# A change to a kernel

A Trainium2 kernel in raw Bass. Each change is traced through the code before it is run; then its result is given, and at the end why.

## The inputs

From the reference program:

~~~python
D_MODEL = 1024
BATCH = 1
SEQ = 512
DEPTH = 1
DEC_BATCH = 1
DEC_SEQ = 1024
PAST_LEN = 128
HEAD_DIM = 64
H_A = 8
KV_A = 2
G_A = H_A // KV_A
H_B = 8
KV_B = 2
G_B = H_B // KV_B
D_A = H_A * HEAD_DIM
D_B = H_B * HEAD_DIM
D_MIX = D_A + D_B
IN_COLS = (H_A + 2 * KV_A + H_B + 2 * KV_B) * HEAD_DIM
WINDOW = 128
BLOCK = 128
KSPAN = BLOCK + 2 * WINDOW
NUM_BUCKETS = 32
MAX_DISTANCE = 128
GRID_W = 64
ROPE_THETA = 10000.0
AX_PAIRS = HEAD_DIM // 4
N_EXPERTS = 16
CAPACITY_FACTOR = 2
D_EXPERT = 512
D_PLE = 256
EPS = 1e-6
NEG = -1e30
kernel_name = "hymba_hybrid_encoder_ec_moe"
_drawn_inputs = setup_inputs
def setup_inputs(seed: int = 0) -> dict:
    key = jax.random.key(seed)
    ks = jax.random.split(key, 24)
    f = jnp.float32
    def nrm(k, shape, scale):
        return jax.random.normal(k, shape, f) * scale
    def gain(k, shape):
        return 1.0 + 0.02 * jax.random.normal(k, shape, f)
    return {
        "x_prompt": nrm(ks[0], (BATCH, SEQ, D_MODEL), 1.0),
        "x_sample": nrm(ks[1], (DEC_BATCH, DEC_SEQ, D_MODEL), 1.0),
        "p_prompt": nrm(ks[2], (DEPTH, BATCH, SEQ, D_PLE), 1.0),
        "p_sample": nrm(ks[3], (DEPTH, DEC_BATCH, DEC_SEQ, D_PLE), 1.0),
        "g_attn": gain(ks[4], (DEPTH, D_MODEL)),
        "w_in": nrm(ks[5], (DEPTH, D_MODEL, IN_COLS), D_MODEL ** -0.5),
        "sink_a": nrm(ks[6], (DEPTH, H_A), 0.5),
        "rel_bias": nrm(ks[7], (NUM_BUCKETS, H_A), 0.5),
        "gq_b": gain(ks[8], (DEPTH, HEAD_DIM)),
        "gk_b": gain(ks[9], (DEPTH, HEAD_DIM)),
        "g_out_a": gain(ks[10], (DEPTH, D_A)),
        "g_out_b": gain(ks[11], (DEPTH, D_B)),
        "w_out": nrm(ks[12], (DEPTH, D_MIX, D_MODEL), D_MIX ** -0.5),
        "g_ffn": gain(ks[13], (DEPTH, D_MODEL)),
        "w_router": nrm(ks[14], (DEPTH, D_MODEL, N_EXPERTS), D_MODEL ** -0.5),
        "w_gate": nrm(ks[15], (DEPTH, N_EXPERTS, D_MODEL, D_EXPERT), D_MODEL ** -0.5),
        "w_up": nrm(ks[16], (DEPTH, N_EXPERTS, D_MODEL, D_EXPERT), D_MODEL ** -0.5),
        "w_down": nrm(ks[17], (DEPTH, N_EXPERTS, D_EXPERT, D_MODEL), D_EXPERT ** -0.5),
        "g_ple": gain(ks[18], (DEPTH, D_MODEL)),
        "w_ple_gate": nrm(ks[19], (DEPTH, D_MODEL, D_MODEL), D_MODEL ** -0.5),
        "w_ple_proj": nrm(ks[20], (DEPTH, D_PLE, D_MODEL), D_PLE ** -0.5),
        "g_final": gain(ks[21], (D_MODEL,)),
    }
def setup_inputs(seed=0):
    import zlib
    import numpy as np
    out = dict(_drawn_inputs(seed))
    spreads = {}
    factors = {'sink_a': 8.0,
     'gq_b': 4.538,
     'gk_b': 4.208,
     'g_out_a': 4.457,
     'g_out_b': 4.335,
     'g_ffn': 4.518,
     'g_ple': 8.0,
     'g_final': 2.746}
    for name, (base, spread) in spreads.items():
        noise = np.random.default_rng([zlib.crc32(name.encode()), seed]).standard_normal(out[name].shape)
        drawn = base * np.exp(spread * noise) if base else spread * noise
        out[name] = __import__('jax').numpy.asarray(drawn.astype(out[name].dtype))
    for name, factor in factors.items():
        out[name] = (out[name] * factor).astype(out[name].dtype)
    return out
~~~

## The kernel

This version passes the check below. Parts that the changes do not touch are left out, as marked.

~~~python
from contextlib import ExitStack
import numpy as np
import concourse.bass as bass
from concourse import mybir
F32 = mybir.dt.float32
F32R = mybir.dt.float32r
U32 = mybir.dt.uint32
ALU = mybir.AluOpType
ACT = mybir.ActivationFunctionType
AX = mybir.AxisListType
P = 128
T_SAMPLE, T_PROMPT = 1024, 512
TOKENS = T_SAMPLE + T_PROMPT
TILES = TOKENS // P
SAMPLE_TILES = T_SAMPLE // P
D = 1024
KC = D // P
HD = 64
HEADS = 8
KV = 2
# ... lines 21 to 23 left out
BANK = 512
# ... lines 25 to 29 left out
EXPERTS = 16
D_EXPERT = 512
D_PLE = 256
PROMPT_ROW = 32
EPS = 1e-6
GRID_W = 64
ROPE_THETA = 10000.0
class Arena:
    def __init__(self, nc, ctx, stage, kept=None):
        self.nc, self.ctx, self.stage = nc, ctx, stage
        self.held, self.kept, self.before = [], kept, None
        if kept is None:
            ctx.callback(self.give_back)
    def sb(self, name, shape, dt=F32):
        return self.ctx.enter_context(self.nc.sbuf_tensor(f"{self.stage}_{name}", shape, dt))
    def sb_both(self, name, shape):
        self.sb(f"{name}_space", shape)
        at = self.nc.sbuf_base - 4 * int(np.prod(shape[1:]))
        return [self.nc.alloc_sbuf_tensor_at(f"{self.stage}_{name}{kind}", shape, dt, offset=at)
                for kind, dt in (("", F32), ("_r", F32R))]
    def ps(self, name, shape, dt=F32):
        return self.ctx.enter_context(self.nc.psum_tensor(f"{self.stage}_{name}", shape, dt))
    def sem(self, name):
        self.held.append(self.nc.alloc_semaphore(f"{self.stage}_{name}"))
        return self.held[-1]
# ... lines 55 to 57 left out
        self.kept.before = self
# ... lines 59 to 64 left out
    def __init__(self, kept):
        self.f32, self.r = kept.sb("ident", [P, P]), kept.sb("ident_r", [P, P], F32R)
        self.cleared, self.ready = kept.sem("ident_cleared"), kept.sem("ident_ready")
# ... lines 68 to 75 left out
    def __init__(self, a, name, chunks, cols, ring, hi=None, lo=None):
        self.chunks, self.cols, self.ring = chunks, cols, ring
        self.raw = a.sb(f"{name}_raw", [P, ring, cols])
        self.hi = a.sb(f"{name}_hi", [P, chunks, cols], F32R) if hi is None else hi
        self.lo = a.sb(f"{name}_lo", [P, chunks, cols], F32R) if lo is None else lo
        self.landed = a.sems(f"{name}_landed", ring)
        self.hi_made, self.lo_made = a.sem(f"{name}_hi_made"), a.sem(f"{name}_lo_made")
# ... lines 83 to 95 left out
FC = D_EXPERT // P
UNIT = FC * BANK
RAW = 6
def expert_unit(w_gate, w_up, w_down, e, j):
    w, row = ((w_gate, w_up)[j % 2], e) if j < 4 else (w_down, e - 1)
    part = j // 2 if j < 4 else j - 4
# ... lines 102 to 106 left out
    def __init__(self, a):
        self.table, self.hot = a.sb("table", [BUCKETS, HEADS]), a.sb("hot", [BUCKETS, REL])
        self.outside, self.rows = a.sb("outside", [HEADS, REL]), a.sb("rows", [HEADS, REL])
        self.p_rows = a.ps("p_rows", [HEADS, REL])
        self.landed, self.looked, self.added, self.stored = (
            a.sem(n) for n in ("bias_landed", "bias_looked", "bias_added", "bias_stored"))
# ... lines 113 to 126 left out
def project_inputs(nc, kept, unit, x, w_in, g_attn, gqk, rope, rel_bias, hot, outside, qT_d, kT_d, v_d, rel_d, ahead):
    RING = 3
    with ExitStack() as ctx:
        a = Arena(nc, ctx, "proj", kept)
        ident, ident_r = unit.f32, unit.r
        sb, sem, sems = a.sb, a.sem, a.sems
# ... lines 133 to 149 left out
        v_sb = sb("v", [P, 2, 2 * KV * HD])
# ... lines 151 to 171 left out
        xT_made, h_hi_made, h_lo_made, mm_done = sem("xT_made"), sem("h_hi_made"), sem("h_lo_made"), sem("mm_done")
        act_step, dve_step, pool_step = sem("act_step"), sem("dve_step"), sem("pool_step")
        qk_round, qk_copied = sem("qk_round"), sem("qk_copied")
        sp_turn = sem("sp_turn")
        q_stored, k_stored, v_stored = ahead.q_stored, ahead.k_stored, ahead.v_stored
        a.begin()
        block = ctx.enter_context(nc.Block())
        A_SQ, A_V, A_KA_HI, A_Q_HI, A_QB_HI, A_KB_HI, A_STEPS = 1, 2, 3, 4, 5, 6, 6
# ... lines 180 to 187 left out
        def _(sp):
# ... lines 189 to 199 left out
            sp.dma_start(gqk_all[:].rearrange("p a d -> p (a d)"), gqk.partition_broadcast(P)).then_inc(gqk_landed, 16)
            for k in range(3, KC):
# ... lines 202 to 216 stand in the diff
                sp.wait_ge(normed, t - 1)
                sp.sem_inc(sp_turn, 1)
                sp.dma_start(x_sb[:, s, :], x[bass.ds(row, P), :]).then_inc(x_landed[s], 16)
# ... lines 220 to 237 left out
        def _(pool):
# ... lines 239 to 496 left out
class AttentionAhead:
    def __init__(self, nc, held, rel_d, sink, g_mix, qT_d, kT_d, v_d):
        self.nc, self.rel_d, self.sink, self.g_mix = nc, rel_d, sink, g_mix
        self.qT_d, self.kT_d, self.v_d = qT_d, kT_d, v_d
# ... lines 501 to 507 left out
        self.stored = [held.sem(f"stored{g}") for g in "ab"]
# ... lines 509 to 513 left out
        self.q_stored, self.k_stored, self.v_stored = (
            held.sem("q_stored"), held.sem("k_stored"), held.sems("v_stored", 2))
        self.first_landed = {0: held.sem("sample_first_landed"), SAMPLE_TILES: held.sem("prompt_first_landed")}
    def place(self, name, shape, dt=F32):
        self.low -= 4 * int(np.prod(shape[1:]))
        return self.nc.alloc_sbuf_tensor_at(f"ahead_{name}", shape, dt, offset=self.low)
    def reserve(self, ctx):
        ctx.enter_context(self.nc.sbuf_tensor("ahead", [P, (self.nc.sbuf_top - self.low) // 4], F32, side="right"))
# ... lines 522 to 533 left out
        row, landed = tile0 * P, self.first_landed[tile0]
# ... lines 535 to 543 left out
def attend(nc, kept, unit, stage, tile0, n, qT_d, kT_d, v_d, ahead, mixed_d, w_next=None, out_w=None):
# ... lines 545 to 547 left out
    with ExitStack() as ctx:
        a = Arena(nc, ctx, stage, kept)
        ident, ident_r = unit.f32, unit.r
        sb, sem, sems = a.sb, a.sem, a.sems
# ... lines 552 to 589 left out
        t_done = sem("t_done")
        t_out = sems("t_out", 2)
        sp_turn, dve_turn = sem("sp_turn"), sem("dve_turn")
        A, B = 0, 1
# ... lines 594 to 601 left out
        stored = ahead.stored
# ... lines 603 to 620 left out
        def run(engine, tile, begun=False):
            if not begun:
                tile(0, 0, True, False)
            with engine.Fori(0, (n - 2) // 2) as m:
                tile(m * 2 + 1, 1, False, False)
                tile(m * 2 + 2, 0, False, False)
            tile(n - 1, 1, False, True)
# ... lines 628 to 662 left out
            def step(i, s, last=False):
                load(i + 1, 1 - s, False, last)
                store(i - 1, A)
                store(i - 1, B)
# ... lines 667 to 687 left out
            def root(i, g):
                pool.wait_ge(meaned[g], i + 1)
                pool.tensor_tensor(rinv[g][:], mean[g][:], nhalf[:], ALU.pow).then_inc(rooted[g], 1)
# ... lines 691 to 879 left out
            def rows(i, g):
                dve.wait_ge(o_turned[g], i + 1)
                dve.wait_ge(share_made[g], i + 1)
                dve.tensor_tensor(o[g][:].rearrange("p (k g) d -> p g k d", k=KV),
                                  p_ot[:].rearrange("p g (k d) -> p g k d", k=KV),
                                  share[g][:].rearrange("p (k g) -> p g k", k=KV).unsqueeze(3)
                                  .broadcast_to([P, GROUP, KV, HD]), ALU.mult).then_inc(o_made[g], 1)
# ... lines 887 to 947 left out
            normalise(n - 1, B)
# ... lines 949 to 960 stand in the diff
        ident, ident_r = unit.f32, unit.r
        sb, sem, sems = a.sb, a.sem, a.sems
        w_hi, w_lo = out_parts(out_w)
        ple = sb("ple", [P, 2, D])
# ... lines 965 to 969 left out
        x1, (h_sb, h_r) = sb("x1", [P, 2, D]), a.sb_both("h", [P, 2, D])
        sq = sb("sq", [P, D], mybir.dt.bfloat16)
# ... lines 972 to 989 stand in the diff
         logits_made, ntop_made, exp_made, share_made, aff_made, affT_made, affT_out) = (sem(n) for n in (
             "mT_made", "m_hi_made", "m_lo_made", "mm_done", "x1_made", "squared", "meaned", "rooted", "h_made",
             "hT_made", "hT_out", "logits_made", "ntop_made", "exp_made", "share_made", "aff_made", "affT_made",
# ... lines 993 to 1002 stand in the diff
        def run(engine, step, last):
            for t in range(1, 4):
                step(t, t % 2)
            with engine.Fori(2, last // 2) as i:
                for k in range(2):
                    step(i * 2 + k, k)
        def inside(t):
            return not isinstance(t, int) or 0 <= t < N
        def later(t, n):
# ... lines 1012 to 1017 stand in the diff
                return slice(t * P, (t + 1) * P) if isinstance(t, int) else bass.ds(sp.snap(t * P), P)
            def load(t, s):
                at = rows(t)
                if later(t, 2):
                    sp.wait_ge(mT_made, t - 1)
                    sp.sem_inc(sp_turn, 1)
                sp.dma_start(m_sb[:, s, :], mixed_d[at, :]).then_inc(m_landed[s], 16)
# ... lines 1025 to 1028 left out
            def store(t, s):
                at = rows(t)
                sp.wait_ge(x1_made, t + 1)
                sp.sem_inc(sp_turn, 1)
                sp.dma_start(acc_d[at, :], x1[:, s, :]).then_inc(x1_stored[s], 16)
                sp.wait_ge(h_made, t + 1)
                sp.sem_inc(sp_turn, 1)
                sp.dma_start(h_d[at, :], h_sb[:, s, :]).then_inc(h_stored[s], 16)
            def step(t, s):
                if inside(t + 1):
                    load(t + 1, 1 - s)
# ... lines 1040 to 1055 stand in the diff
                step(t, t % 2)
            with sp.Fori(2, N // 2 - 1) as i:
                for k in range(2):
                    step(i * 2 + k, k)
# ... lines 1060 to 1066 stand in the diff
                    sp.dma_start(raw_slots(ring)[:, n], expert_unit(*experts_w, n // 4, n % 4)).then_inc(
# ... lines 1068 to 1079 stand in the diff
            def root(t, s):
                pool.wait_ge(squared, t + 1)
# ... lines 1082 to 1097 stand in the diff
                act.wait_ge(mT_made, t + 1)
                if later(t, 2):
                    act.wait_ge(mm_done, (t - 1) * 2)
                act.activation(m_hi[:, s, :, :], p_mT[:], ACT.Copy).then_inc(m_hi_made, 1)
# ... lines 1102 to 1112 left out
            def softmax(t):
                act.wait_ge(ntop_made, t + 1)
                act.activation(e_r[:], p_r, ACT.Exp, bias=ntop[:], accum_out=total[:]).then_inc(
                    exp_made, 1)
            def step(t, s):
                if inside(t):
                    high(t, s)
                if inside(t - 2):
                    copy_hT(t - 2)
                if inside(t - 1):
# ... lines 1123 to 1160 stand in the diff
                dve.wait_ge(m_hi_made, t + 1)
                dve.tensor_tensor(m_lo[:, s, :, :], p_mT[:], m_hi[:, s, :, :].bitcast(F32),
                                  ALU.subtract).then_inc(m_lo_made, 1)
            def add_x(t, s):
                dve.wait_ge(mm_done, t * 2 + 2)
                dve.wait_ge(x_landed[s], before(t, s) + 16)
                if later(t, 2):
                    dve.wait_ge(x1_stored[s], before(t, s))
                dve.tensor_tensor(x1[:, s, :], p_out[:], x_sb[:, s, :], ALU.add).then_inc(x1_made, 1)
            def norm(t, s):
# ... lines 1171 to 1173 left out
                dve.scalar_tensor_tensor(out=h_sb[:, s, :], in0=x1[:, s, :], scalar=rinv[:, s, :], in1=g_all[:],
                                         op0=ALU.mult, op1=ALU.mult).then_inc(h_made, 1)
            def top(t):
                dve.wait_ge(logits_made, t + 1)
                dve.tensor_reduce(ntop[:], p_r, AX.X, ALU.max, negate=True).then_inc(ntop_made, 1)
            def affinity(t):
                dve.wait_ge(exp_made, t + 1)
                dve.reciprocal(share[:], total[:]).then_inc(share_made, 1)
                dve.wait_ge(share_made, t + 1)
# ... lines 1183 to 1257 stand in the diff
                pe.wait_ge(m_landed[s], before(t, s) + 16)
                if later(t, 1):
                    pe.wait_ge(m_lo_made, t)
                for k in range(KC):
                    mm = pe.transpose(p_mT[:, k, :].bitcast(F32R), m_r[:, s, k * P:(k + 1) * P], ident_r[:])
                mm.then_inc(mT_made, 1)
            def product(t, s, c):
# ... lines 1265 to 1268 left out
                cols = slice(c * BANK, (c + 1) * BANK)
                for k in range(KC):
                    for n, (m, ww) in enumerate(((m_hi, w_hi), (m_hi, w_lo), (m_lo, w_hi))):
                        mm = pe.matmul(p_out[:, cols], m[:, s, k, :], ww[:, k, cols],
# ... lines 1273 to 1281 left out
            def logits(t):
# ... lines 1283 to 1288 left out
                for k in range(KC):
                    mm = pe.matmul(p_r, hT[:, k, :], w_r[:, k, :], start=(k == 0),
# ... lines 1291 to 1297 left out
            def step(t, s):
# ... lines 1299 to 1305 left out
                    turn_h(t - 2, s)
                if inside(t - 1):
# ... lines 1308 to 1359 stand in the diff
        self.x = ring[:, 0:self.X * D].rearrange("p (s d) -> p s d", d=D)
        self.g = kept.sb("g_ple", [P, D])
        self.x_landed, self.g_landed = kept.sems("tail_x_landed", self.X), kept.sem("g_ple_landed")
        self.sample_added, self.prompt_added = kept.sem("sample_added"), kept.sem("prompt_added")
    def load_gain(self, sp, g_ple):
# ... lines 1365 to 1371 stand in the diff
    SPLIT, PER = 3, 6
    UNITS = PER * E
    PG_UNITS = KC * D // UNIT
    X_ROUNDS, H_ROUNDS = 3, 2
    ROUNDS = X_ROUNDS + H_ROUNDS
    with ExitStack() as ctx:
        a = Arena(nc, ctx, "moe", kept)
# ... lines 1379 to 1388 stand in the diff
        (hid_s, hid_s_r), (hid_r, hid_r_r) = a.sb_both("hid_s", [S, D_EXPERT]), a.sb_both("hid_r", [R, D_EXPERT])
        hT_hi, hT_lo, hT_r = sb("hT_hi", [P, FC, S], F32R), sb("hT_lo", [P, FC, S], F32R), sb("hT_r", [P, FC, R])
        p_g, p_u, p_gu = a.ps("p_g", [S, BANK]), a.ps("p_u", [S, BANK]), a.ps("p_gu", [P, BANK])
        p_y, p_yr = a.ps("p_y", [S, 2, BANK]), a.ps("p_yr", [P, BANK])
        p_t = a.ps("p_t", [P, 2, BANK])
# ... lines 1394 to 1400 stand in the diff
        silu_made, mul_made = sem("silu_made"), sem("mul_made")
# ... lines 1402 to 1420 left out
        def later(e, n):
            return not is_int(e) or e >= n
        def x_round(e):
            return 0 if is_int(e) and e == 0 else e * ROUNDS - H_ROUNDS
# ... lines 1425 to 1436 left out
        def _(sp):
            def step(e):
                for j, n, at in units(e):
                    if is_int(n) and n < RAW:
                        continue
                    src = expert_unit(w_gate, w_up, w_down, e if is_int(e) else sp.snap(e), j)
                    sp.wait_ge(pair_done, (n - RAW) // 2 + 1 if is_int(n) else
                               first_pair(e) + j // 2 - RAW // 2 + 1)
                    sp.sem_inc(sp_turn, 1)
                    sp.dma_start(raw[:, at % RAW], src).then_inc(raw_landed[at % RAW], 16)
# ... lines 1447 to 1453 left out
            for m in range(PG_UNITS):
                n = UNITS + m
                sp.wait_ge(pair_done, (n - RAW) // 2 + 1)
                sp.dma_start(raw[:, n % RAW].rearrange("p a c -> p (a c)").rearrange("p (k c) -> p k c", c=D),
                             w_pg.rearrange("(k p) c -> p k c", p=P)[:, 2 * m:2 * m + 2, :]).then_inc(
# ... lines 1459 to 1462 left out
            for t in range(following.X):
                following.load(sp, acc_d, t)
# ... lines 1465 to 1476 stand in the diff
                    if e:
                        pool.wait_ge(added, 16 * e)
# ... lines 1479 to 1485 stand in the diff
                    gather(e + 3)
# ... lines 1487 to 1497 left out
        def _(act):
# ... lines 1499 to 1502 left out
            def split(e, t):
                n, at = to_split(e, t)
# ... lines 1505 to 1720 left out
        ident, ident_r = unit.f32, unit.r
        sb, sem, sems = a.sb, a.sem, a.sems
# ... lines 1723 to 1735 left out
        normed, T_made, hi_made, lo_made, mm_done, gated, scaled, x3_made, y_made = (
            sem(n) for n in ("normed", "T_made", "hi_made", "lo_made", "mm_done", "gated", "scaled", "x3_made",
                             "y_made"))
# ... lines 1739 to 1741 left out
        N = TILES
# ... lines 1743 to 1772 left out
            def root(t, way, s):
                pool.wait_ge(squared[way], t + 1)
                pool.tensor_tensor(mean[:, way, s:s + 1], ss[:, way, s:s + 1], eps[:], ALU.add).then_inc(meaned[way], 1)
                pool.wait_ge(meaned[way], t + 1)
                pool.tensor_tensor(rinv[:, way, s:s + 1], mean[:, way, s:s + 1], nhalf[:], ALU.pow).then_inc(
                    rooted[way], 1)
# ... lines 1779 to 1815 left out
            def step(t):
                if t < N:
                    high(t)
                if t >= 1:
                    sigmoid(t - 1)
                    square_out(t - 1)
                if t + 2 < N:
                    square(t + 2)
# ... lines 1824 to 1899 left out
def encoder_layer(nc, i, y):
# ... lines 1901 to 1904 left out
    v_d = scratch("v_d", (TOKENS, 2 * KV * HD))
    rel_d = scratch("rel_d", (P, HEADS, REL + P))
    mixed_d = scratch("mixed_d", (TOKENS, D))
    acc_d = scratch("acc_d", (TOKENS, D))
    h_d = scratch("h_d", (TOKENS, D))
    ple_d = scratch("ple_d", (TOKENS, D))
    with ExitStack() as ctx:
        kept = Arena(nc, ctx, "kept")
        unit = Identity(kept)
        gates, slots = kept.sb("gates", [P, PROMPT_ROW + EXPERTS]), kept.sb("slots", [P, PROMPT_ROW + EXPERTS], U32)
        raw_landed, ple_stored = kept.sems("raw_landed", RAW), kept.sems("ple_stored", 2)
        experts_w = i["w_gate"], i["w_up"], i["w_down"]
        ahead = AttentionAhead(nc, kept, rel_d, i["sink_a"], i["g_mix"], qT_d, kT_d, v_d)
        project_inputs(nc, kept, unit, i["x"], i["w_in"], i["g_attn"], i["gqk"], i["rope"], i["rel_bias"], i["hot"],
                       i["outside"], qT_d, kT_d, v_d, rel_d, ahead)
        with ExitStack() as both:
            ahead.reserve(both)
            attend(nc, kept, unit, "sample", 0, SAMPLE_TILES, qT_d, kT_d, v_d, ahead, mixed_d)
            here = nc.sbuf_base
            out_w = kept.sb("out_w", [P, 2 * KC * D], F32R)
            ring = nc.alloc_sbuf_tensor_at("ring", [P, 2 * KC * D], F32, offset=here)
# ... lines 1926 to 1936 stand in the diff
    rel = np.arange(-(2 * P - 1), 2 * P + 1)
# ... lines 1938 to 1947 left out
def rope_rows():
    pos = np.arange(T_SAMPLE)
    freqs = np.float32(ROPE_THETA) ** (-np.arange(HD // 4, dtype=np.float32) / np.float32(HD // 4))
    row, col = (pos // GRID_W).astype(np.float32), (pos % GRID_W).astype(np.float32)
# ... lines 1952 to 1954 left out
    rows = np.concatenate([cos, sin], axis=1).astype(np.float32)
    return np.concatenate([rows, rows[:T_PROMPT]])
def kernel(**inputs):
# ... lines 1958 to 1962 left out
    at = np.cumsum([0, a_q, a_kv, a_kv, a_q, a_kv, a_kv])
    qa, ka, va, qb, kb, vb = (w[:, at[n]:at[n + 1]] for n in range(6))
# ... lines 1965 to 1977 stand in the diff
    for name in ("w_gate", "w_up"):
        w = arrays[name].reshape(EXPERTS, 2, FC, P, D_EXPERT)
        arrays[name] = np.ascontiguousarray(w.transpose(0, 1, 3, 2, 4)).reshape(EXPERTS, 2, P, UNIT)
# ... lines 1981 to 1989 left out
~~~

## The check

Each version is built for the chip and then run in the instruction-level simulator with its race detector on. The run must end, and the outputs must be finite and agree with the reference within bounds. A version can fail by a data race, a semaphore race, a deadlock, NaN or inf, wrong values, a read of memory that it has not written, or a refusal by the build. The simulator fills memory that was never written with NaN and refuses most reads of bytes that still belong to an earlier tile.

## Change 1, to the kernel above

~~~diff
--- before.py
+++ after.py
@@ -202,15 +202,15 @@
                 load_w(k)
             def store(t, s):
                 row = sp.snap(t * P)
+                sp.wait_ge(act_step, t * A_STEPS + A_V)
+                sp.sem_inc(sp_turn, 1)
+                sp.dma_start(v_d[bass.ds(row, P), :], v_sb[:, s, :]).then_inc(v_stored[s], 16)
                 sp.wait_ge(qk_copied, t * 6 + 4)
                 sp.sem_inc(sp_turn, 1)
                 sp.dma_start(qT_d[bass.ds(row, P), :], qT[:].bitcast(F32).rearrange("p h q -> p (h q)")).then_inc(q_stored, 16)
                 sp.wait_ge(qk_copied, t * 6 + 6)
                 sp.sem_inc(sp_turn, 1)
                 sp.dma_start(kT_d[:, :, bass.ds(row, P)], kT[:].bitcast(F32)).then_inc(k_stored, 16)
-                sp.wait_ge(act_step, t * A_STEPS + A_V)
-                sp.sem_inc(sp_turn, 1)
-                sp.dma_start(v_d[bass.ds(row, P), :], v_sb[:, s, :]).then_inc(v_stored[s], 16)
             def load(t, s):
                 row = sp.snap(t * P)
                 sp.wait_ge(squared, t - 1)
@@ -949,12 +949,24 @@
 def out_parts(out_w):
     parts = out_w[:].rearrange("p (a k c) -> p a k c", a=2, k=KC)
     return parts[:, 0], parts[:, 1]
-def mix_and_route(nc, kept, unit, x, mixed_d, out_w, ring, g_ffn, w_router, p, w_pp, acc_d, h_d, ple_d, gates, slots,
-                  experts_w, raw_landed, stored, ple_stored):
+class ExpertRows:
+    def __init__(self, kept, h_d, slots, ring, ring_r):
+        self.h_d, self.slots, self.prompt_rows = h_d, slots, 2 * T_PROMPT // EXPERTS
+        self.rows, self.rows_r = (part[:, RAW * UNIT:].rearrange("p (a d) -> p a d", d=D) for part in (ring, ring_r))
+        self.xs_landed, self.xr_landed = kept.sem("xs_landed"), kept.sem("xr_landed")
+    def gather_sample(self, pool, e):
+        pool.indirect_dma_start(out=self.rows[:, 0, :], out_offset=None, in_=self.h_d, in_offset=bass.IndirectOffsetOnAxis(
+            ap=self.slots[:, e:e + 1], axis=0)).then_inc(self.xs_landed, 16)
+    def gather_prompt(self, pool, e):
+        n = self.prompt_rows
+        pool.indirect_dma_start(out=self.rows[0:n, 1, :], out_offset=None, in_=self.h_d, in_offset=bass.IndirectOffsetOnAxis(
+            ap=self.slots[0:n, PROMPT_ROW + e:PROMPT_ROW + e + 1], axis=0)).then_inc(self.xr_landed, 16)
+def mix_and_route(nc, kept, unit, x, mixed_d, out_w, ring, g_ffn, w_router, pT, w_pp, acc_d, h_d, ple_d, gates, slots,
+                  experts_w, raw_landed, expert_rows, stored, ple_stored):
     CAP, HALF = 2 * T_SAMPLE // EXPERTS, 2 * T_PROMPT // EXPERTS
-    ROWS = PROMPT_ROW + EXPERTS
-    ROUNDS = CAP // 8
-    ALONE = ROUNDS - HALF // 8
+    LIST_ROWS = 3 * 32 + EXPERTS
+    S_HALF, P_HALF = T_SAMPLE // 2, T_PROMPT // 2
+    AHEAD = 4
     PC = D_PLE // P
     with ExitStack() as ctx:
         a = Arena(nc, ctx, "mix", kept)
@@ -972,18 +984,20 @@
         ss, mean, rinv = sb("ss", [P, 2, 1]), sb("mean", [P, 2, 1]), sb("rinv", [P, 2, 1])
         ntop, e_r, total, share = sb("ntop", [P, 1]), sb("e_r", [P, EXPERTS]), sb("total", [P, 1]), sb("share", [P, 1])
         aff = sb("aff", [P, EXPERTS])
-        work = sb("work", [ROWS, 2, T_SAMPLE])
-        best, at, at_f = sb("best", [ROWS, CAP]), sb("at", [ROWS, CAP], U32), sb("at_f", [ROWS, CAP])
+        work = sb("work", [LIST_ROWS, 2, S_HALF])
+        best, at = sb("best", [LIST_ROWS, CAP]), sb("at", [LIST_ROWS, CAP], U32)
+        value, place = sb("value", [LIST_ROWS, CAP]), sb("place", [LIST_ROWS, CAP])
+        first_wins, place_of, delta = (sb(n, [P, EXPERTS]) for n in ("first_wins", "place_of", "delta"))
         w_p = Weights(a, "w_p", PC, D, PC)
-        p_sb, p_sb_r = a.sb_both("p", [P, TILES, D_PLE])
-        pT = sb("pT", [P, 2, PC, P])
-        pT_hi, pT_lo = sb("pT_hi", [P, 2, PC, P], F32R), sb("pT_lo", [P, 2, PC, P], F32R)
+        pT_sb = sb("pT", [P, TILES, PC, P])
+        pT_hi, pT_lo = sb("pT_hi", [P, AHEAD, PC, P], F32R), sb("pT_lo", [P, AHEAD, PC, P], F32R)
         hT = sb("hT", [P, KC, P])
         p_big = a.ps("p_big", [P, 2, D])
         p_out, p_mT = p_big[:, 0, :], p_big[:, 1, :].rearrange("p (k q) -> p k q", k=KC)
         p_hT = a.ps("p_hT", [P, KC, P])
-        p_small, p_pT = a.ps("p_small", [P, BANK]), a.ps("p_pT", [P, 2, PC * P])
-        p_r, p_aff, p_slots = p_small[:, 0:EXPERTS], p_small[0:EXPERTS, P:2 * P], p_small[:, 2 * P:2 * P + 2 * ROWS]
+        p_small = a.ps("p_small", [P, BANK])
+        p_r, p_aff = p_small[:, 0:EXPERTS], p_small[0:EXPERTS, P:2 * P]
+        p_list = a.ps("p_list", [P, 4, P])
         consts, g_landed = sem("consts"), sem("g_landed")
         m_landed, x_landed, sp_turn = sems("m_landed", 2), sems("x_landed", 2), sem("sp_turn")
         (mT_made, m_hi_made, m_lo_made, mm_done, x1_made, squared, meaned, rooted, h_made, hT_made, hT_out,
@@ -993,10 +1007,10 @@
              "affT_out"))
         x1_stored, h_stored = sems("x1_stored", 2), sems("h_stored", 2)
         blank, found, indexed, struck = sem("blank"), sem("found"), sem("indexed"), sem("struck")
-        counted, moved, turned, handed = sem("counted"), sem("moved"), sem("turned"), sem("handed")
+        listed, turned, merged, handed = sem("listed"), sem("turned"), sem("merged"), sem("handed")
         p_landed = sem("p_landed")
-        pT_made, pT_out, pT_hi_made, pT_lo_made, ple_done, ple_out = (
-            sem(n) for n in ("pT_made", "pT_out", "pT_hi_made", "pT_lo_made", "ple_done", "ple_out"))
+        pT_hi_made, pT_lo_made, ple_done, ple_out = (
+            sem(n) for n in ("pT_hi_made", "pT_lo_made", "ple_done", "ple_out"))
         a.begin()
         block = ctx.enter_context(nc.Block())
         N = TILES
@@ -1012,6 +1026,11 @@
             return not isinstance(t, int) or t >= n
         def before(t, s):
             return (t - s) * 8
+        def ple_slot(t):
+            return (t + 1) % 2
+        SEARCHES = ((0, EXPERTS, S_HALF, CAP), (32, EXPERTS, S_HALF, CAP), (64, 32 + EXPERTS, P_HALF, HALF))
+        ROUNDS = [size // 8 for _, _, _, size in SEARCHES]
+        OPS = [3 * n - 1 for n in ROUNDS]
         @block.sync
         def _(sp):
             def rows(t):
@@ -1040,16 +1059,14 @@
                 if inside(t - 1):
                     store(t - 1, 1 - s)
             def store_ple(t, s):
-                at = rows(t)
                 sp.wait_ge(ple_out, t + 1)
-                sp.sem_inc(sp_turn, 1)
-                sp.dma_start(ple_d[at, :], ple[:, s, :]).then_inc(ple_stored[s], 16)
+                sp.dma_start(ple_d[t * P:(t + 1) * P, :], ple[:, s, :]).then_inc(ple_stored[s], 16)
             load(0, 0)
             sp.dma_start(g_all[:], g_ffn.partition_broadcast(P)).then_inc(g_landed, 16)
             sp.dma_start(w_r[:], w_router.rearrange("(k p) e -> p k e", p=P)).then_inc(g_landed, 16)
             load(1, 1)
             w_p.load(sp, w_pp, 0, PC)
-            sp.dma_start(p_sb[:], p.rearrange("(t p) c -> p t c", p=P)).then_inc(p_landed, 16)
+            sp.dma_start(pT_sb[:].rearrange("p t k q -> p (t k q)"), pT).then_inc(p_landed, 16)
             for done in stored:
                 sp.wait_ge(done, 16 * N + 16)
             for t in range(1, 4):
@@ -1060,7 +1077,7 @@
             for t in range(N - 2, N + 1):
                 step(t, t % 2)
             for t in range(N):
-                store_ple(t, t % 2)
+                store_ple(t, ple_slot(t))
                 if t % 2:
                     n = t // 2
                     sp.wait_ge(mm_done, 2 * N)
@@ -1068,12 +1085,9 @@
                         raw_landed[n], 16)
             for s in range(2):
                 sp.wait_ge(x1_stored[s], 8 * N)
-                sp.wait_ge(h_stored[s], 8 * N)
         @block.gpsimd
         def _(pool):
             pool.memset(work[:], -1.0).then_inc(blank, 1)
-            pool.memset(best[:], 0.0).then_inc(blank, 1)
-            pool.memset(at[:], 0).then_inc(blank, 1)
             pool.memset(nhalf[:], -0.5).then_inc(consts, 1)
             pool.memset(eps[:], EPS).then_inc(consts, 1)
             pool.wait_ge(consts, 2)
@@ -1082,16 +1096,28 @@
                 pool.tensor_tensor(mean[:, s, :], ss[:, s, :], eps[:], ALU.add).then_inc(meaned, 1)
                 pool.wait_ge(meaned, t + 1)
                 pool.tensor_tensor(rinv[:, s, :], mean[:, s, :], nhalf[:], ALU.pow).then_inc(rooted, 1)
-            def low_p(t, s):
+            def low_p(t):
                 pool.wait_ge(pT_hi_made, t + 1)
-                pool.tensor_tensor(pT_lo[:, s], pT[:, s], pT_hi[:, s].bitcast(F32), ALU.subtract).then_inc(
-                    pT_lo_made, 1)
-            with pool.Fori(0, N // 2) as i:
+                if t >= AHEAD:
+                    pool.wait_ge(ple_done, t - AHEAD + 1)
+                pool.tensor_tensor(pT_lo[:, t % AHEAD], pT_sb[:, t], pT_hi[:, t % AHEAD].bitcast(F32),
+                                   ALU.subtract).then_inc(pT_lo_made, 1)
+            with pool.Fori(0, N // 2 - 1) as i:
                 for k in range(2):
                     root(i * 2 + k, k)
-            with pool.Fori(0, N // 2) as i:
-                for k in range(2):
-                    low_p(i * 2 + k, k)
+            for t in range(AHEAD):
+                low_p(t)
+            root(N - 2, 0)
+            root(N - 1, 1)
+            for t in range(AHEAD, N):
+                low_p(t)
+            for s in range(2):
+                pool.wait_ge(h_stored[s], 8 * N)
+            pool.wait_ge(mm_done, 2 * N)
+            pool.wait_ge(handed, 2)
+            expert_rows.gather_sample(pool, 0)
+            pool.wait_ge(handed, 4)
+            expert_rows.gather_prompt(pool, 0)
         @block.scalar
         def _(act):
             def high(t, s):
@@ -1123,38 +1149,33 @@
                     square(t - 1, 1 - s)
                 if inside(t - 2):
                     softmax(t - 2)
-            def split_p(t, s):
-                act.wait_ge(pT_made, t + 1)
-                if later(t, 2):
-                    act.wait_ge(ple_done, t - 1)
-                act.activation(pT[:, s], p_pT[:, s, :].rearrange("p (k q) -> p k q", k=PC), ACT.Copy).then_inc(
-                    pT_out, 1)
-                act.wait_ge(pT_out, t + 1)
-                act.activation(pT_hi[:, s], pT[:, s], ACT.Copy).then_inc(pT_hi_made, 1)
-            def out_p(t, s):
+            def split_p(t):
+                if t == 0:
+                    act.wait_ge(p_landed, 16)
+                if t >= AHEAD:
+                    act.wait_ge(ple_done, t - AHEAD + 1)
+                act.activation(pT_hi[:, t % AHEAD], pT_sb[:, t], ACT.Copy).then_inc(pT_hi_made, 1)
+            def out_p(t):
+                s = ple_slot(t)
                 act.wait_ge(ple_done, t + 1)
-                if later(t, 2):
-                    act.wait_ge(ple_stored[s], before(t, s))
+                if t >= 2:
+                    act.wait_ge(ple_stored[s], t // 2 * 16)
                 act.activation(ple[:, s, :], p_big[:, s, :], ACT.Copy).then_inc(ple_out, 1)
+                if t + AHEAD < N:
+                    split_p(t + AHEAD)
             high(0, 0)
             for k in range(PC):
                 w_p.high(act, k)
             run(act, step, N)
-            split_p(0, 0)
-            split_p(1, 1)
+            for t in range(AHEAD):
+                split_p(t)
             step(N, 0)
-            out_p(0, 0)
-            split_p(2, 0)
+            out_p(0)
             copy_hT(N - 1)
-            out_p(1, 1)
-            split_p(3, 1)
+            out_p(1)
             softmax(N - 1)
-            with act.Fori(2, N // 2) as i:
-                for k in range(2):
-                    out_p(i * 2 + k - 2, k)
-                    split_p(i * 2 + k, k)
-            for t in (N - 2, N - 1):
-                out_p(t, t % 2)
+            for t in range(2, N):
+                out_p(t)
         @block.vector
         def _(dve):
             def low(t, s):
@@ -1183,75 +1204,116 @@
                 if later(t, 1):
                     dve.wait_ge(affT_made, t)
                 dve.tensor_scalar(aff[:], e_r[:], share[:], None, ALU.mult).then_inc(aff_made, 1)
-            def copy_aff(t, s):
+            def copy_aff(t):
                 dve.wait_ge(affT_made, t + 1)
-                if isinstance(t, int) and t >= SAMPLE_TILES:
-                    c = (t - SAMPLE_TILES) * P
-                    out = work[PROMPT_ROW:ROWS, 0, c:c + P]
+                if t < SAMPLE_TILES:
+                    row, c = 32 * (t // 4), t % 4 * P
                 else:
-                    out = work[0:EXPERTS, 0, slice(t * P, (t + 1) * P) if isinstance(t, int) else bass.ds(t * P, P)]
-                dve.tensor_copy(out, p_aff).then_inc(affT_out, 1)
-            def search(first, last):
+                    row, c = 32 * (2 + (t - SAMPLE_TILES) // 2), t % 2 * P
+                dve.tensor_copy(work[row:row + EXPERTS, 0, c:c + P], p_aff).then_inc(affT_out, 1)
+            def search(which, first, last):
+                row, n_rows, tokens, _ = SEARCHES[which]
+                rows = slice(row, row + n_rows)
+                rounds_ago, strikes_ago = sum(ROUNDS[:which]), sum(n - 1 for n in ROUNDS[:which])
                 for n in range(first, last):
                     r, operation = divmod(n, 3)
-                    rows = slice(0, EXPERTS if r < ALONE else ROWS)
                     eight = slice(8 * r, 8 * r + 8)
-                    here, there = work[rows, r % 2, :], work[rows, 1 - r % 2, :]
+                    here, there = work[rows, r % 2, 0:tokens], work[rows, 1 - r % 2, 0:tokens]
                     if operation == 0:
                         if r == 0:
-                            dve.wait_ge(affT_out, SAMPLE_TILES)
+                            dve.wait_ge(affT_out, (SAMPLE_TILES // 2, SAMPLE_TILES, TILES)[which])
                         else:
-                            dve.wait_ge(struck, r)
-                        if r == ALONE:
-                            dve.wait_ge(affT_out, TILES)
+                            dve.wait_ge(struck, strikes_ago + r)
                         dve.max(best[rows, eight], here).then_inc(found, 1)
                     elif operation == 1:
-                        dve.wait_ge(found, r + 1)
+                        dve.wait_ge(found, rounds_ago + r + 1)
                         dve.max_index(at[rows, eight], best[rows, eight], here).then_inc(indexed, 1)
-                    elif r < ROUNDS - 1:
+                    else:
                         dve.match_replace(there, best[rows, eight], here, -1.0).then_inc(struck, 1)
-            def step(t, s, first=0, last=0):
+            def backwards(ap):
+                step, n = ap.ap[1]
+                return bass.AP(ap.tensor, ap.offset + (n - 1) * step, [ap.ap[0], [-step, n]])
+            def list_sample():
+                dve.wait_ge(indexed, sum(ROUNDS[:2]))
+                one, two = slice(0, EXPERTS), slice(32, 32 + EXPERTS)
+                dve.tensor_copy(place[one, :], at[one, :]).then_inc(listed, 1)
+                dve.tensor_copy(place[two, :], backwards(at[two, :])).then_inc(listed, 1)
+                dve.tensor_copy(value[two, :], backwards(best[two, :])).then_inc(listed, 1)
+            def list_prompt():
+                dve.wait_ge(indexed, sum(ROUNDS))
+                for row, order in ((64, lambda ap: ap), (96, backwards)):
+                    rows = slice(row, row + EXPERTS)
+                    for out, ap in ((place, at), (value, best)):
+                        dve.tensor_copy(out[rows, :].rearrange("p (a c) -> p a c", a=2),
+                                        order(ap[rows, 0:HALF]).unsqueeze(1).broadcast_to([EXPERTS, 2, HALF])).then_inc(
+                                            listed, 1)
+            def merge(group, col, apart, at_least):
+                cols = slice(col, col + EXPERTS)
+                one, two, place_one, place_two = (p_list[:, n, 0:EXPERTS] for n in range(4))
+                dve.wait_ge(turned, group + 1)
+                dve.tensor_copy(first_wins[:], two).then_inc(merged, 1)
+                dve.tensor_copy(place_of[:], place_two).then_inc(merged, 1)
+                dve.wait_ge(merged, 7 * group + 2)
+                dve.tensor_tensor(gates[:, cols], one, first_wins[:], ALU.max).then_inc(handed, 1)
+                dve.tensor_tensor(first_wins[:], one, first_wins[:], ALU.is_ge).then_inc(merged, 1)
+                dve.tensor_scalar(place_of[:], place_of[:], float(apart), None, ALU.add).then_inc(merged, 1)
+                dve.wait_ge(merged, 7 * group + 4)
+                dve.tensor_tensor(delta[:], place_one, place_of[:], ALU.subtract).then_inc(merged, 1)
+                dve.wait_ge(merged, 7 * group + 5)
+                dve.tensor_tensor(delta[:], delta[:], first_wins[:], ALU.mult).then_inc(merged, 1)
+                dve.wait_ge(merged, 7 * group + 6)
+                dve.tensor_tensor(place_of[:], place_of[:], delta[:], ALU.add).then_inc(merged, 1)
+                dve.wait_ge(merged, 7 * group + 7)
+                dve.tensor_scalar(slots[:, cols], place_of[:], float(at_least), None, ALU.add).then_inc(handed, 1)
+            class Searching:
+                def __init__(self):
+                    self.which, self.done = 0, 0
+                def take(self, n, searches=2):
+                    while n and self.which < searches:
+                        part = min(n, OPS[self.which] - self.done)
+                        search(self.which, self.done, self.done + part)
+                        self.done, n = self.done + part, n - part
+                        if self.done == OPS[self.which]:
+                            self.which, self.done = self.which + 1, 0
+            searching = Searching()
+            def step(t, s, takes):
+                searches = 1 if t < SAMPLE_TILES + 2 else 2
                 if inside(t):
                     low(t, s)
                 if inside(t - 3):
-                    copy_aff(t - 3, 1 - s)
-                search(first, last)
+                    copy_aff(t - 3)
+                searching.take(takes[0], searches)
                 if inside(t - 1):
                     add_x(t - 1, 1 - s)
                 if inside(t - 2):
                     top(t - 2)
+                searching.take(takes[1], searches)
                 if inside(t - 1):
                     norm(t - 1, 1 - s)
                 if inside(t - 2):
                     affinity(t - 2)
-            dve.wait_ge(blank, 3)
+                searching.take(takes[2], searches)
+            dve.wait_ge(blank, 1)
             low(0, 0)
             for k in range(PC):
                 w_p.low(dve, k)
             dve.wait_ge(g_landed, 32)
-            run(dve, step, N - 2)
-            step(N - 2, 0, 0, 4)
-            search(4, 7)
-            step(N - 1, 1, 7, 11)
-            search(11, 16)
-            step(N, 0, 16, 20)
-            search(20, 22)
-            copy_aff(N - 2, 0)
-            search(22, 3 * ALONE)
+            for t in range(1, N):
+                step(t, t % 2, (6, 2, 6) if t >= SAMPLE_TILES // 2 + 2 else (0, 0, 0))
+            step(N, 0, (6, 2, 0))
+            copy_aff(N - 2)
+            searching.take(8)
             top(N - 1)
+            searching.take(1)
             affinity(N - 1)
-            copy_aff(N - 1, 1)
-            search(3 * ALONE, 3 * ROUNDS)
-            dve.wait_ge(indexed, ROUNDS)
-            dve.tensor_copy(at_f[:], at[:]).then_inc(counted, 1)
-            prompt = slice(PROMPT_ROW, ROWS)
-            dve.tensor_copy(best[prompt, 0:HALF], best[prompt, HALF:CAP]).then_inc(moved, 1)
-            dve.wait_ge(counted, 1)
-            dve.tensor_scalar(at_f[prompt, 0:HALF], at_f[prompt, HALF:CAP], float(T_SAMPLE), None, ALU.add).then_inc(
-                moved, 1)
-            dve.wait_ge(turned, 1)
-            dve.tensor_copy(gates[:], p_slots[:, 0:ROWS]).then_inc(handed, 1)
-            dve.tensor_copy(slots[:], p_slots[:, ROWS:2 * ROWS]).then_inc(handed, 1)
+            searching.take(sum(OPS))
+            list_sample()
+            copy_aff(N - 1)
+            search(2, 0, 6)
+            merge(0, 0, S_HALF, 0)
+            search(2, 6, OPS[2])
+            list_prompt()
+            merge(1, PROMPT_ROW, P_HALF, T_SAMPLE)
         @block.tensor
         def _(pe):
             def turn_m(t, s):
@@ -1308,52 +1370,46 @@
                     product(t - 1, 1 - s, 1)
                 if inside(t - 2):
                     logits(t - 2)
-            def turn_p(t, s):
-                if later(t, 1):
-                    pe.wait_ge(pT_out, t)
-                else:
-                    pe.wait_ge(p_landed, 16)
-                for k in range(PC):
-                    mm = pe.transpose(p_pT[:, s, k * P:(k + 1) * P].bitcast(F32R), p_sb_r[:, t, k * P:(k + 1) * P],
-                                      ident_r[:])
-                mm.then_inc(pT_made, 1)
-            def product_p(t, s):
+            def product_p(t):
+                s = ple_slot(t)
                 pe.wait_ge(pT_lo_made, t + 1)
-                if later(t, 2):
+                if t >= 2:
                     pe.wait_ge(ple_out, t - 1)
                 elif t == 0:
                     pe.wait_ge(w_p.lo_made, PC)
+                else:
                     pe.wait_ge(x1_made, N)
                 for c in range(2):
                     cols = slice(c * BANK, (c + 1) * BANK)
                     for k in range(PC):
                         for n, (m, ww) in enumerate(((pT_hi, w_p.hi), (pT_hi, w_p.lo), (pT_lo, w_p.hi))):
-                            mm = pe.matmul(p_big[:, s, cols], m[:, s, k, :], ww[:, k, cols],
+                            mm = pe.matmul(p_big[:, s, cols], m[:, t % AHEAD, k, :], ww[:, k, cols],
                                            start=(k == 0 and n == 0), stop=(k == PC - 1 and n == 2))
                 mm.then_inc(ple_done, 1)
+            def turn_lists(group):
+                pe.wait_ge(listed, (3, 7)[group])
+                if group:
+                    pe.wait_ge(handed, 2)
+                one, two = (slice(row, row + EXPERTS) for row in ((0, 32), (64, 96))[group])
+                for n, (lists, rows) in enumerate(((value if group else best, one), (value, two), (place, one), (place, two))):
+                    mm = pe.transpose(p_list[:, n, 0:EXPERTS], lists[rows, :], ident[rows, rows])
+                mm.then_inc(turned, 1)
             turn_m(0, 0)
             run(pe, step, N)
-            turn_p(0, 0)
-            turn_p(1, 1)
             step(N, 0)
-            product_p(0, 0)
-            turn_p(2, 0)
+            product_p(0)
             turn_aff(N - 2)
             turn_h(N - 1, 1)
-            product_p(1, 1)
-            turn_p(3, 1)
+            product_p(1)
             logits(N - 1)
-            product_p(2, 0)
-            turn_p(4, 0)
+            product_p(2)
             turn_aff(N - 1)
-            for t in range(3, N):
-                product_p(t, t % 2)
-                if t + 2 < N:
-                    turn_p(t + 2, t % 2)
-            pe.wait_ge(moved, 2)
-            pe.wait_ge(affT_out, N)
-            pe.transpose(p_slots[:, 0:ROWS], best[:], ident[0:ROWS, 0:ROWS])
-            pe.transpose(p_slots[:, ROWS:2 * ROWS], at_f[:], ident[0:ROWS, 0:ROWS]).then_inc(turned, 1)
+            turn_lists(0)
+            for t in range(3, 7):
+                product_p(t)
+            turn_lists(1)
+            for t in range(7, N):
+                product_p(t)
 class TailInputs:
     X = 4
     def __init__(self, kept, ring):
@@ -1365,7 +1421,7 @@
         sp.dma_start(self.g[:], g_ple.partition_broadcast(P)).then_inc(self.g_landed, 16)
     def load(self, sp, acc_d, t):
         sp.dma_start(self.x[:, t % self.X, :], acc_d[t * P:(t + 1) * P, :]).then_inc(self.x_landed[t % self.X], 16)
-def experts(nc, kept, unit, h_d, acc_d, w_gate, w_up, w_down, gates, slots, ring, ring_r, raw_landed, w_pg, pg_hi, pg_lo,
+def experts(nc, kept, unit, h_d, acc_d, w_gate, w_up, w_down, gates, slots, ring, raw_landed, expert_rows, w_pg, pg_hi, pg_lo,
             g_ple, following, ple_stored):
     S, R = 2 * T_SAMPLE // EXPERTS, 2 * T_PROMPT // EXPERTS
     E = EXPERTS
@@ -1379,10 +1435,8 @@
         ident, ident_r = unit.f32, unit.r
         sb, sem = a.sb, a.sem
         raw = raw_slots(ring)
-        rows = ring[:, RAW * UNIT:].rearrange("p (a d) -> p a d", d=D)
-        xs, xr, ys, yr = rows[:, 0, :], rows[0:R, 1, :], rows[:, 2, :], rows[0:R, 3, :]
-        rows_r = ring_r[:, RAW * UNIT:].rearrange("p (a d) -> p a d", d=D)
-        xs_r, xr_r = rows_r[:, 0, :], rows_r[0:R, 1, :]
+        ys, yr = expert_rows.rows[:, 2, :], expert_rows.rows[0:R, 3, :]
+        xs_r, xr_r = expert_rows.rows_r[:, 0, :], expert_rows.rows_r[0:R, 1, :]
         w_hi, w_lo = sb("w_hi", [P, SPLIT, FC, BANK], F32R), sb("w_lo", [P, SPLIT, FC, BANK], F32R)
         xT_hi, xT_lo, xT_r = sb("xT_hi", [P, KC, S], F32R), sb("xT_lo", [P, KC, S], F32R), sb("xT_r", [P, KC, R])
         silu_s, silu_r = sb("silu_s", [S, D_EXPERT]), sb("silu_r", [P, D_EXPERT])
@@ -1394,7 +1448,7 @@
         sp_turn, pe_turn = sem("sp_turn"), sem("pe_turn")
         hi_made, lo_made = sem("hi_made"), sem("lo_made")
         unit_done, pair_done = sem("unit_done"), sem("pair_done")
-        xs_landed, xr_landed = sem("xs_landed"), sem("xr_landed")
+        xs_landed, xr_landed = expert_rows.xs_landed, expert_rows.xr_landed
         t_done, t_out = sem("t_done"), sem("t_out")
         pg_hi_made = sem("pg_hi_made")
         x_hi_made, h_hi_made = sem("x_hi_made"), sem("h_hi_made")
@@ -1465,12 +1519,9 @@
         @block.gpsimd
         def _(pool):
             def gather(e):
-                if e:
-                    pool.wait_ge(t_done, x_round(e - 1) + X_ROUNDS)
-                pool.indirect_dma_start(out=xs, out_offset=None, in_=h_d, in_offset=bass.IndirectOffsetOnAxis(
-                    ap=slots[:, e:e + 1], axis=0)).then_inc(xs_landed, 16)
-                pool.indirect_dma_start(out=xr, out_offset=None, in_=h_d, in_offset=bass.IndirectOffsetOnAxis(
-                    ap=slots[0:R, PROMPT_ROW + e:PROMPT_ROW + e + 1], axis=0)).then_inc(xr_landed, 16)
+                pool.wait_ge(t_done, x_round(e - 1) + X_ROUNDS)
+                expert_rows.gather_sample(pool, e)
+                expert_rows.gather_prompt(pool, e)
             def scatter(e):
                 for half, y, added, rows, col in ((0, ys, ys_added, S, e), (1, yr, yr_added, R, PROMPT_ROW + e)):
                     pool.wait_ge(weighed, 4 * e + 2 * half + 2)
@@ -1479,7 +1530,7 @@
                     pool.indirect_dma_start(out=acc_d, out_offset=bass.IndirectOffsetOnAxis(
                         ap=slots[0:rows, col:col + 1], axis=0), in_=y, in_offset=None,
                         compute_op=ALU.add).then_inc(added, 16)
-            for e in range(3):
+            for e in range(1, 3):
                 gather(e)
             for e in range(E):
                 if e + 3 < E:
@@ -1926,11 +1977,12 @@
             ring_r = nc.alloc_sbuf_tensor_at("ring_r", [P, 2 * KC * D], F32R, offset=here)
             attend(nc, kept, unit, "prompt", SAMPLE_TILES, TILES - SAMPLE_TILES, qT_d, kT_d, v_d, ahead, mixed_d,
                    i["w_out"], out_w)
-        mix_and_route(nc, kept, unit, i["x"], mixed_d, out_w, ring, i["g_ffn"], i["w_router"], i["p"], i["w_ple_proj"],
-                      acc_d, h_d, ple_d, gates, slots, experts_w, raw_landed, ahead.stored, ple_stored)
+        expert_rows = ExpertRows(kept, h_d, slots, ring, ring_r)
+        mix_and_route(nc, kept, unit, i["x"], mixed_d, out_w, ring, i["g_ffn"], i["w_router"], i["pT"], i["w_ple_proj"],
+                      acc_d, h_d, ple_d, gates, slots, experts_w, raw_landed, expert_rows, ahead.stored, ple_stored)
         pg_hi, pg_lo = kept.sb("pg_hi", [P, KC, D], F32R), kept.sb("pg_lo", [P, KC, D], F32R)
         following = TailInputs(kept, ring)
-        experts(nc, kept, unit, h_d, acc_d, *experts_w, gates, slots, ring, ring_r, raw_landed, i["w_ple_gate"], pg_hi,
+        experts(nc, kept, unit, h_d, acc_d, *experts_w, gates, slots, ring, raw_landed, expert_rows, i["w_ple_gate"], pg_hi,
                 pg_lo, i["g_ple"], following, ple_stored)
         embed_out(nc, kept, unit, acc_d, ple_d, pg_hi, pg_lo, following, i["g_final"], y)
 def t5_buckets():
@@ -1965,13 +2017,14 @@
     hot, outside = t5_buckets()
     arrays = {
         "x": np.concatenate([i["x_sample"][0], i["x_prompt"][0]]),
-        "p": np.concatenate([i["p_sample"][0, 0], i["p_prompt"][0, 0]]),
         "w_in": np.ascontiguousarray(np.concatenate([qb, kb, ka, vb, va, qa], axis=1)),
         "gqk": np.concatenate([i["gq_b"][0], i["gk_b"][0]]),
         "g_mix": np.concatenate([i["g_out_a"][0], i["g_out_b"][0]]),
         "rope": rope_rows(), "hot": hot, "outside": outside,
         "g_final": i["g_final"], "rel_bias": i["rel_bias"],
     }
+    p = np.concatenate([i["p_sample"][0, 0], i["p_prompt"][0, 0]]).reshape(TILES, P, D_PLE // P, P)
+    arrays["pT"] = np.ascontiguousarray(p.transpose(3, 0, 2, 1)).reshape(P, TILES * D_PLE)
     for name in ("g_attn", "sink_a", "w_out", "g_ffn", "w_router", "w_gate", "w_up", "w_down", "g_ple",
                  "w_ple_gate", "w_ple_proj"):
         arrays[name] = i[name][0]
~~~

### Trace

1. The hunks, in order.
 - `project_inputs.store`: the `v_d` store moves ahead of the q and k stores. It touches `act_step`, `qk_copied`, `v_stored`.
 - New `ExpertRows` in `kept`: ring rows 0 and 1, `xs_landed`, `xr_landed`.
 - Mix buffers: `work` [112,2,512], `best`, `at`, `value`, `place`, `pT_sb`, four-slot `pT_hi`/`pT_lo`; PSUM `p_list` replaces `p_pT`.
 - Semaphores: `listed`, `merged` added; `counted`, `moved`, `pT_made`, `pT_out` dropped.
 - SP: `ple_slot`, the `pT` load, `h_stored` waits dropped.
 - Pool: two memsets dropped, `low_p` interleaved, first gathers added.
 - ACT: `split_p`, `out_p` reordered.
 - DVE: three searches, lists, merges, unrolled steps.
 - PE: no p transposes, `turn_lists`.
 - `experts`: gather 0 removed. Host: `pT`.

2. `store` in projection. The wait `act_step >= t*6+2` is unchanged and only comes earlier. Could it block the q store in a cycle? A_V is step 2 of ACT's six and the v store needs nothing from the q or k stores. Counts on `v_stored[s]` are the same. The full ACT body is left out; nothing printed makes step 2 depend on SP's q store of the same tile.

3. Space. PSUM: `p_big` 8192 bytes, `p_hT` 4096, `p_small` 2048, `p_list` 4*128*4 = 2048: 16384, exactly eight banks, as before. SBUF: `work` falls by 4096, `pT` loses 2048, `pT_hi`/`pT_lo` gain 4096 together, the lists gain 512 and three small tiles are added. `pT_sb` equals the old `p`. The net change is about zero or below. Semaphores: two move to `kept`, mix loses two net.

4. Host layout. p becomes [t,q,k,c], and `transpose(3,0,2,1)` gives [c,t,k,q], flattened to 12*256 per row. `pT_sb` is [P,t,k,q]. So `m[:, t % AHEAD, k, :]` has channel c of chunk k on the partition, as the old transposes gave.

5. PLE slots. `product_p(0)` writes `p_big[:,1]`, which was `p_mT`. Who still reads it? DVE `low(11)` and ACT `high(11)`; `product(11)` consumes `m_lo` of tile 11, and DVE makes that after `m_hi_made`. The wait line of `product` is left out, but the passing kernel needs it for that operand. `product_p(1)` writes slot 0, which `add_x(11)` reads: the new `else: pe.wait_ge(x1_made, N)` covers it. For t=2, `ple_out >= 1` frees slot 1; for t=11, `ple_out >= 10` covers tile 9. `out_p(2)` waits `ple_stored[1] >= 16`, tile 0's store; `out_p(11)` waits 80 on slot 0, where tiles 1,3,5,7,9 give 80. Totals per semaphore stay 96.
 `split_p(4)` and `low_p(4)` both wait `ple_done >= 1` before slot 0 of `pT_hi`/`pT_lo` is rewritten. Tile 11 waits 8, covering tile 7.

6. Does Pool's new order deadlock? Roots 0 to 9, `low_p(0..3)`, then roots 10 and 11. `low_p(3)` needs ACT's `split_p(3)`, after ACT step 11. ACT step 11 needs `softmax(9)`, hence DVE `top(9)`, which stands in step 11 before `norm(10)`, the first user of root 10. `square(10)` needs only `add_x(10)`, also before `norm(10)`. So ACT leaves step 11 without root 10; Pool proceeds and DVE finishes `norm(10)`. ACT step 12 then squares tile 11, before any `out_p`, so root 11 follows.
 At the end, ACT `out_p(0)` needs `product_p(0)`, issued after PE step 12; `copy_hT(11)` follows `turn_h(11)`; `softmax(11)` follows `top(11)`. `turn_aff(11)` comes on PE before `turn_lists(0)`, so `copy_aff(11)` can finish before `merge(0)`. `turn_lists(1)` waits `handed >= 2` from `merge(0)`, which needs only `turned >= 1`. No cycle appears.

7. Search schedule. ROUNDS = [16,16,8], OPS = [47,47,23]. Step 6 issues `copy_aff(3)` before search 0's wait of 4. Steps 6, 7, 8 take 42 operations; step 9 takes 5 more and `searches=1` stops there. Step 10 issues `copy_aff(7)`, then search 1 waits 8: met. Steps 10 and 11 take 28, step 12 makes 36, then 44, 45 and 47. `take(sum(OPS))` stops at `searches=2`. Search 2 waits 12 after `copy_aff(11)`.
 Strikes are 15, 15, 7. Search 1, r=1 waits 16; search 2, r=1 waits 31; `found` in search 2 waits 33 at r=0. All agree with the increments.

8. Unwritten memory. `best` and `at` lose their memsets. Rows 0:16 and 32:48 receive all 128 columns; rows 64:112 columns 0:64 only. `list_prompt` reads `0:HALF`; `value` and `place` at 64:80 and 96:112 are filled to 128 through the broadcast. `work` rows 80:96 hold the -1 memset, waited by `blank >= 1`. Group 0 uses `best` for list one, so `value[0:16]` is not read. Gates and slots columns 16:32 are no longer written; the printed gathers and scatters use only `e` and `PROMPT_ROW + e`. The gates reads are left out.

9. Merge values. Descending 128 against reversed 128 under elementwise max gives the top 128 of both; prompt likewise with 64. Place is two + 512 (or 256), replaced by one where `is_ge`, plus 0 or 1024: small integers, exact in fp32. `backwards` starts at offset + (n-1) with step -1, inside the row.

10. Merge ordering. Per group `merged` rises 7, and the waits 2,4,5,6,7 match. `first_wins` is rewritten by `is_ge` directly after the gates max reads it, with no semaphore. Is that a race? It is a write after a read on VectorE, with no wait between the two; every read after write here has a wait. Each `tensor_tensor` has one PSUM input at most.

11. `turn_lists`: inputs at partitions 0/32 or 64/96, K=16, identity at the same partitions, output [128,16]; those starts are legal row positions. Different row tiles write one bank back to back, and the Trainium skill (PSUM) warns that this can collide on silicon when they overlap. Whether the simulator models overlap between two PE instructions is not shown. The bytes are disjoint and one engine issues them. This remains the open risk. DVE against PE on `p_list` is closed by `turned` and `handed >= 2`.

12. Early gathers. `gather_sample` writes ring row 0, bytes shared with `out_w`; `pool.wait_ge(mm_done, 2 * N)` ends PE's reads. `h_d` is complete by `h_stored[s] >= 96`, and slots by `handed >= 2`, then 4. `merge(1)` writes columns 32:48 while gather 0 reads column 0: disjoint. The landed semaphores live in `kept`, `experts` issues 1 and 2 and then e+3, so totals stay 16 per expert.

13. Forecast: a pass. The riskiest new access is the gather over `out_w`'s bytes, closed by `pool.wait_ge(mm_done, 2 * N)`. The residual doubt is the row-tile writes into `p_list`, which would show as a PSUM conflict.

Verdict before the run: it passes the check (chance of passing: 72 in 100).

### Result

The version failed with a data race.

~~~text
PsumBankConflict: PSUM bank conflict (core 0): PE WRITE(mix_p_list) and the earlier PE WRITE(mix_p_list) both use PSUM bank 7, partitions 0-31, and nothing orders them: the earlier instruction is PE instruction #3890 and engine PE is only synchronized with PE instructions through #3876. PSUM collision: two Tensor Engine matmuls from different row tiles (stationary operands at SBUF partitions 0 and 32, tiling mode 32x128) write the same PSUM bank quadrant (partitions 0-127 and 0-127) without ordering. The PE array runs different row tiles of one tiling mode concurrently; on trn2 this is NRT error 1004 (PSUM_COLLISION) at 4 or more fp32 columns per matmul and silently wrong sums at 1-2 columns.
Prior Instruction I-7164 :  PE Matmult wait:S[mix_listed]>=3 out=[dt.float32@mix_p_list_set:[[512, 128], [1, 16]]] in=[dt.float32@kept_ident_set:[[128, 16], [1, 16]], dt.float32@mix_best_set:[[128, 16], [1, 128]]] start_tensor_calc=True stop_tensor_calc=True is_transpose=True tile_size=(32, 128) tile_position=(0, 0) 
Current Instruction I-7165 :  PE Matmult out=[dt.float32@mix_p_list_set+128:[[512, 128], [1, 16]]] in=[dt.float32@kept_ident_set+4128:[[128, 16], [1, 16]], dt.float32@mix_value_set+4096:[[128, 16], [1, 128]]] start_tensor_calc=True stop_tensor_calc=True is_transpose=True tile_size=(32, 128) tile_position=(32, 0) 
~~~

## Trying a fix

Step 11's open risk is the fault: I-7164 and I-7165 are `turn_lists(0)`'s `best` and `value` transposes, at tile positions (0, 0) and (32, 0), writing bank 7 unordered. PSUM is full, so one completion wait between each group's row tiles is needed; group 1 (64 and 96) repeats it.

~~~diff
--- before.py
+++ after.py
@@ -1251,5 +1251,5 @@
                 cols = slice(col, col + EXPERTS)
                 one, two, place_one, place_two = (p_list[:, n, 0:EXPERTS] for n in range(4))
-                dve.wait_ge(turned, group + 1)
+                dve.wait_ge(turned, 2 * group + 2)
                 dve.tensor_copy(first_wins[:], two).then_inc(merged, 1)
                 dve.tensor_copy(place_of[:], place_two).then_inc(merged, 1)
@@ -1392,7 +1392,10 @@
                     pe.wait_ge(handed, 2)
                 one, two = (slice(row, row + EXPERTS) for row in ((0, 32), (64, 96))[group])
-                for n, (lists, rows) in enumerate(((value if group else best, one), (value, two), (place, one), (place, two))):
-                    mm = pe.transpose(p_list[:, n, 0:EXPERTS], lists[rows, :], ident[rows, rows])
-                mm.then_inc(turned, 1)
+                for part, rows in enumerate((one, two)):
+                    if part:
+                        pe.wait_ge(turned, 2 * group + 1)
+                    for n, lists in ((part, value if group or part else best), (2 + part, place)):
+                        mm = pe.transpose(p_list[:, n, 0:EXPERTS], lists[rows, :], ident[rows, rows])
+                    mm.then_inc(turned, 1)
             turn_m(0, 0)
             run(pe, step, N)
~~~

Each group now issues both transposes of one row tile, waits for `turned`, then issues the other two. The counts are 1 and 2, then 3 and 4; `merge` waits for 2 and 4. Between groups, `handed >= 2` follows `merge(0)`'s wait and orders the tiles. PE waits only on its own issued work, so no cycle arises. No space or semaphore is added. The remaining risk is a later fault in the merges or early gathers, which the first run did not reach. Chance of passing: 83 in 100.

The patched version passed the check.

The pass confirms that one completion wait in each group orders its two row tiles, and that `merge`'s new counts, the merges and the early gathers get through the check; the patched version was not run on a chip. The patch cures the fault. That PSUM is full rules out a new bank, but not the reuse of a bank whose earlier uses are over, so the wait between the row tiles is one cure and not the only one. It gives up only the overlap of a group's two row tiles, and keeps the three searches, the lists and the early gathers.

## Why change 1 failed

The deciding rule is in the Trainium skill (PSUM) and in the message: different row tiles may not access one PSUM bank at once, and software must order them. Before the change, the transposes of `best[:]` and `at_f[:]` both started at partition 0, so one row tile made both writes into `p_small`. The hazard is one of the chip too, where the same page reports the collision as measured. This kernel on a chip: not run.

The trace in hindsight. Step 11 reached the right lines and the right warning, then weighed against them: "The bytes are disjoint and one engine issues them." Neither fact is a defence when the two writes come from different row tiles. Step 3 had already worked out that `p_list` takes 2048 bytes, one bank, and step 11 had the starts 0/32 and 64/96. What was missing was a search for an ordering edge inside the loop; the only increment is `mm.then_inc(turned, 1)` after it.

The doubt whether the simulator models the overlap should not have carried a pass, since the check runs with the race detector on and fails a version for a data race. Step 13 then ranked the gather above this pair.

Steps 3 and 7, on the space and on the search counts, hold.

To carry over. When a change issues matmuls or transposes whose operands start at different 32-partition rows, compare the stationary operands' start partitions and the output banks. Writes from different row tiles of one tiling mode into one bank and quadrant must be ordered, even on one engine and at disjoint columns; different banks or quadrants, or one row tile for both, also cure the pair.
